# A change to a kernel

A Trainium2 kernel in raw Bass. Each change is traced through the code before it is run; then its result is given, and at the end why.

## The inputs

From the reference program:

~~~python
D_MODEL = 1024
BATCH = 1
SEQ = 256
DEPTH = 2
PLE_DIM = 256
D_FF = 2816
D_RNN = D_MODEL
RNN_BLOCKS = 16
RNN_BW = D_RNN // RNN_BLOCKS
CONV_W = 4
RG_C = 8.0
N_HEADS = 8
HEAD_DIM = 128
D_ATTN = N_HEADS * HEAD_DIM
Q_BLOCK = 128
N_IN = 2 * D_RNN + 3 * D_ATTN + N_HEADS + 2 * D_MODEL
EPS = 1e-6
GRID_W = 64
CTX_LEN = 256
CONV_WIDTH = 31
CONV_PAD = (CONV_WIDTH - 1) // 2
N_Q_HEADS = 16
N_KV_HEADS = 4
HEAD_DIM_2 = 64
WINDOW = 128
BLOCK = 128
ROPE_BASE = 10000.0
NORM_EPS = 1e-6
N_MOD = 9
N_CONV_LAYERS = (DEPTH + 1) // 2
N_ATTN_LAYERS = DEPTH // 2
Q_DIM = N_Q_HEADS * HEAD_DIM_2
KV_DIM = N_KV_HEADS * HEAD_DIM_2
_drawn_inputs = setup_inputs
def setup_inputs(seed=0):
    out = dict(first_inputs(seed))
    for name, value in second_inputs(seed + 1).items():
        if name != "x":
            out[name + "_2"] = value
    return out
def setup_inputs(seed=0):
    import zlib
    import numpy as np
    out = dict(_drawn_inputs(seed))
    spreads = {}
    factors = {'merge_b': 8.0,
     'rg_ba': 24.613,
     'rg_bx': 8.0,
     'q_norm': 5.802,
     'k_norm': 6.455,
     'ple_norm': 4.62,
     'ple_b_gate': 8.0,
     'conv_pw1_b_2': 8.0,
     'conv_dw_b_2': 5.441,
     'conv_ln_g_2': 2.688,
     'conv_ln_b_2': 7.131,
     'conv_pw2_b_2': 4.57,
     'attn_sink_2': 8.0}
    for name, (base, spread) in spreads.items():
        noise = np.random.default_rng([zlib.crc32(name.encode()), seed]).standard_normal(out[name].shape)
        drawn = base * np.exp(spread * noise) if base else spread * noise
        out[name] = __import__('jax').numpy.asarray(drawn.astype(out[name].dtype))
    for name, factor in factors.items():
        out[name] = (out[name] * factor).astype(out[name].dtype)
    return out
~~~

## The kernel

This version passes the check below. Parts that the changes do not touch are left out, as marked.

~~~python
import numpy as np
import concourse.bass as bass
from concourse import mybir
F32 = mybir.dt.float32
F32R = mybir.dt.float32r
ALU = mybir.AluOpType
ACT = mybir.ActivationFunctionType
AX_X = mybir.AxisListType.X
P = 128
T = 256
D = 1024
C = D // P
DEPTH = 2
# ... lines 14 to 33 left out
FFN_UNITS = 34
K_MIX, K_FFN2, K_PLE, K_LAYER = FFN_UNITS, FFN_UNITS + 40, 2 * FFN_UNITS + 40, 2 * FFN_UNITS + 48
K_SECOND = DEPTH * K_LAYER
K2_CONV, K2_PW2 = K_SECOND + FFN_UNITS, K_SECOND + FFN_UNITS + 8
K2_FFN2 = K2_PW2 + 4
K2_L1 = K2_FFN2 + FFN_UNITS
K2_KV = K2_L1 + FFN_UNITS
K2_Q, K2_WO, K2_FFN4 = K2_KV + 2, K2_KV + 6, K2_KV + 10
# ... lines 42 to 45 left out
FFN_STARTS = tuple(l * K_LAYER + j for l in range(DEPTH) for j in (0, K_FFN2)) + (K_SECOND, K2_FFN2, K2_L1, K2_FFN4)
MOD_UNITS = N_MOD * D // 256
BATCH = 4
ADDED_FFNS = (K_SECOND, K2_FFN2, K2_L1)
def batch_places():
    out = [tuple(l * K_LAYER + K_PLE + 2 * m for m in range(BATCH)) for l in range(DEPTH)] + [(K_SECOND,) * BATCH]
    for k, ends in zip(ADDED_FFNS, ((K2_CONV, K2_PW2, K2_FFN2), (K2_L1,), (K2_KV, K2_FFN4))):
# ... lines 53 to 61 left out
ENDS = (K2_CONV, K2_L1, K2_KV)
# ... lines 63 to 89 left out
RAW_OF_UNIT = {k: r for r, (k, i) in enumerate(RING) if i is None}
RAW_OF_MOD = {i: r for r, (k, i) in enumerate(RING) if i is not None}
class Unit:
    def __init__(self, k):
        self.k = k
        self.par = k % 2
        self.raw = RAW_OF_UNIT.get(k, 0)
        self.slot = self.raw % 4
    def later(self, by):
        return Unit(self.k + by)
    def last(self):
        return self.k >= K2_END
    def depth(self):
        if self.k < K_SECOND and self.k % K_LAYER >= K_PLE:
            return C if (self.k % K_LAYER - K_PLE) % 2 == 0 else PLE // P
        for first in FFN_STARTS:
            if first + FFN_UNITS - 4 <= self.k < first + FFN_UNITS:
                return GROUPS[2]
        return C
    def raw_full(self):
        return 32 * (self.raw // 4 + 1)
    def split_free(self, t):
        return 2 * self.k + t + 5
    def hi_done(self, t):
        return 2 * self.k + t + 1
    def lo_done(self, t):
        return 2 * self.k + t + 9
    def mm_done(self, t):
        return 2 * self.k + t + 9
    def banks_free(self):
        return self.k // 2 + 1
    def read_out(self):
        return self.k // 2 + 2
# ... lines 123 to 175 left out
def build(nc, A, out):
    off = [(nc.sbuf_base + 31) // 32 * 32]
    def sb(name, shape, dt=F32, at=None):
        size = 4 * int(np.prod(shape[1:]))
        where = off[0] if at is None else at
        if at is None:
# ... lines 182 to 185 left out
    with ctx:
        XX = sb("XX", [P, 2, C, T])
        Xx, Xc = XX[:, 0], XX[:, 1]
        Hh = sb("Hh", [P, 2, C, T], F32R)
        hh_ctx_at = off[0] - 4 * C * T
        Hl = sb("Hl", [P, 2, C, T], F32R)
# ... lines 192 to 222 left out
        Pp = sb("Pp", [P, 2, 512])
# ... lines 224 to 226 left out
        Rr = sb("Rr", [P, 512])
# ... lines 228 to 264 left out
        probs2 = ((Pp[:, 0, :], Pp[:, 1, :]), (Ss[:], Rr[:]))
# ... lines 266 to 272 left out
        ps = ctx.enter_context(nc.psum_tensor("ps", [P, 8, 512], F32))
        def sem(name):
            return ctx.enter_context(nc.semaphore(name))
        raw_full = [sem(f"raw_full{i}") for i in range(4)]
        hi_done, lo_done, mm_done = sem("hi_done"), sem("lo_done"), sem("mm_done")
        banks_free = [sem(f"banks_free{i}") for i in range(2)]
        par_in, tok_in, small_in, co_in = sem("par_in"), sem("tok_in"), sem("small_in"), sem("co_in")
        x_in = [sem(f"x_in{b}") for b in range(4)]
        zeroed, ones_there, turned, turned_out = sem("zeroed"), sem("ones_there"), sem("turned"), sem("turned_out")
        eps_there, lam_in, lam_exp, c_tanh, c_there, cs_zeroed = (
            sem(n) for n in ("eps_there", "lam_in", "lam_exp", "c_tanh", "c_there", "cs_zeroed"))
# ... lines 284 to 290 stand in the diff
        final_done = sem("final_done")
        ctx_sq, ctx_added, ctx_ss, ctx_std, ctx_root, sqg_done, sqg_mm, r9_there = (
            sem(n) for n in ("ctx_sq", "ctx_added", "ctx_ss", "ctx_std", "ctx_root", "sqg_done", "sqg_mm", "r9_there"))
        tanh_done, fh_done, f_done = sem("tanh_done"), sem("fh_done"), sem("f_done")
        cur_there, wgate_in, wf_in, rg_mm, rg_tanh, la_done, rg_exp, keep_done, root_done = (
            sem(n) for n in ("cur_there", "wgate_in", "wf_in", "rg_mm", "rg_tanh", "la_done", "rg_exp",
                             "keep_done", "root_done"))
        gelu_sq, gelu_arg, gelu_tanh = sem("gelu_sq"), sem("gelu_arg"), sem("gelu_tanh")
        qk_sq, qk_ss, qk_std = sem("qk_sq"), sem("qk_ss"), sem("qk_std")
        f_mm, f_in, f_abs = sem("f_mm"), sem("f_in"), sem("f_abs")
        y_done, yh_done, ya_done = sem("y_done"), sem("yh_done"), sem("ya_done")
        wfh_done, wfs_there, low_there, rq_there, dneg_there, bc_done, qkn_done, s_done, nmax_done, exp_done, pn_done, tr_done, pt_done, pv_done, oh_done, \
            o_done = (sem(n) for n in ("wfh_done", "wfs_there", "low_there", "rq_there", "dneg_there", "bc_done", "qkn_done", "s_done", "nmax_done", "exp_done",
                                       "pn_done", "tr_done", "pt_done", "pv_done", "oh_done", "o_done"))
        r_done = sem("r_done")
        mp_done, mh_done, m_done = sem("mp_done"), sem("mh_done"), sem("m_done")
        p_in, p_turned, pth_done, p_there = (
            sem(n) for n in ("p_in", "p_turned", "pth_done", "p_there"))
        mod_added, half_added, sqh_done = sem("mod_added"), sem("half_added"), sem("sqh_done")
        mod_mm, mod_copied, mod_turned, mod_kept, ro_in = (
            sem(n) for n in ("mod_mm", "mod_copied", "mod_turned", "mod_kept", "ro_in"))
        u_done, taps4_mm, blocks_there, dw_mm = (sem(n) for n in ("u_done", "taps4_mm", "blocks_there", "dw_mm"))
        u_written = sem("u_written")
        shifted_in = [sem(f"shifted_in{i}") for i in range(2)]
        shifted_in_act = [sem(f"shifted_in_act{i}") for i in range(2)]
        last_in, last_in_act = sem("last_in"), sem("last_in_act")
        cv_done, mu_mm, cen_done, csq_done, var_mm, mean_there, var_there, mb_done, cstd_done, z_done, zp_done, zh_done, z_there = (
            sem(n) for n in ("cv_done", "mu_mm", "cen_done", "csq_done", "var_mm", "mean_there", "var_there", "mb_done", "cstd_done",
                             "z_done", "zp_done", "zh_done", "z_there"))
        rot_mm, rot_done, dup_mm, dup_done, sink_mm, sink_done = (
            sem(n) for n in ("rot_mm", "rot_done", "dup_mm", "dup_done", "sink_mm", "sink_done"))
        r2_done = sem("r2_done")
        s2_done, nm2_done, e2_done, pn2_done, tr2_done, pt2_done, pv2_done, oh2_done, o2_done = (
            sem(n) for n in ("s2_done", "nm2_done", "e2_done", "pn2_done", "tr2_done", "pt2_done", "pv2_done",
                             "oh2_done", "o2_done"))
        out_mm, out_copied, stored = sem("out_mm"), sem("out_copied"), sem("stored")
        def bank(u, t, n=512):
# ... lines 328 to 334 left out
        def u_group(slot, g, r):
            return upad[32 * g:32 * g + 32, slot].rearrange("p s c -> p (s c)")[:, r:r + ROW]
        def shifted_row(slot, r):
            return shifted[32 * r:32 * r + 32, slot, :, :, :].rearrange("p g s c -> p g (s c)")[:, :, 0:ROW]
        def rot_bank(i):
            return (4, 5, 4, 6, 7)[i]
        def twice(ap):
            return ap.rearrange("p (s n) -> p s n", s=1).to_broadcast([P, 2, ap.shape[1]])
        def conv_bank(j):
# ... lines 344 to 349 stand in the diff
            return w[:, 0:kc_n, P * t:P * t + P]
        def sums_at(b):
            return sums_of[ON_DVE.index(b) % 2]
        def squares_of(i, n, on_pe=False):
            if n == T:
                return Tt[:, i % 2 if on_pe else min(i, 1), :].rearrange("p (s t n) -> p s t n", s=1, t=2)
            return (Pp if i == 0 else Tt)[:].rearrange("p s (t n) -> p s t n", t=2)
        def quarter(ap, g, n):
            return ap[:, g // 2, P * (g % 2):P * (g % 2) + P] if n > T else ap[:, 0, T // 4 * g:T // 4 * (g + 1)]
# ... lines 359 to 362 left out
        def unscaled(norm):
            return (Hh, Hl) if norm % 4 == 3 else (Fh, Fl)
        def inverse_root(norm):
            return Rr[:, T:2 * T] if norm % 4 == 3 else Ss[:, T:2 * T]
# ... lines 367 to 373 left out
        mod_rows = Rr[:, T:2 * T]
        block = ctx.enter_context(nc.Block())
        @block.sync
        def _(sp):
# ... lines 378 to 405 left out
            def wait_for_slot(u):
# ... lines 407 to 409 left out
                if i is None:
# ... lines 411 to 501 left out
            load_ffn(K_SECOND, A["ffn1_wi_2"][0], A["ffn1_wo_2"][0])
# ... lines 503 to 533 left out
            for i, j in enumerate((4, 5, 0, 1, 2, 3)):
                load_cols(Unit(K2_KV + i), A["attn_w_qkv_2"][0], 256 * j)
# ... lines 536 to 547 left out
        def _(pe):
# ... lines 549 to 562 left out
            def value_products(u, kc):
                for t in range(4):
                    tok = slice((t % 2) * P, (t % 2) * P + P)
                    o = ps[:, 2 * u.par + t // 2, (t % 2) * T:(t % 2 + 1) * T]
                    nc.tensor.matmul(o, Hh[:, t // 2, kc, tok], wh[:, u.par, kc, :], start=(kc == 0 and t % 2 == 0), stop=False,
                                     skip_group_check=True)
                    nc.tensor.matmul(o, Hl[:, t // 2, kc, tok], wh[:, u.par, kc, :], start=False, stop=False,
                                     skip_group_check=True)
                    mm = nc.tensor.matmul(o, Hh[:, t // 2, kc, tok], wl[:, u.par, kc, :], start=False, stop=(kc == C - 1),
# ... lines 572 to 574 left out
            def high_then_low(u, xh, xl, n, kc, low_ready):
# ... lines 576 to 579 left out
                low_ready(kc)
# ... lines 581 to 584 left out
            def two_units(u, xh, xl, n, ready, behind, after_first=None, second=None, low_ready=None):
                v = u.later(1)
                def chunk(w, kc):
                    for t in range(2):
                        mm = three_products(w, xh, xl, n, kc, t)
                        if kc == C - 1:
                            mm.then_inc(mm_done, 1)
                pe.wait_ge(lo_done, u.lo_done(1))
                pe.wait_ge(banks_free[u.par], u.banks_free())
                for kc in range(C + behind):
                    if kc < C:
                        ready(kc)
                        if low_ready is not None:
                            high_then_low(u, xh, xl, n, kc, low_ready)
                        else:
                            chunk(u, kc)
                    if kc == C - 1 and after_first is not None:
                        after_first()
                    if kc == behind:
                        pe.wait_ge(lo_done, v.lo_done(1))
                        pe.wait_ge(banks_free[v.par], v.banks_free())
                    if kc >= behind:
                        (second or chunk)(v, kc - behind)
            def linear(u, xh, xl, n, kc_n=C, ready=None, tiles=(0, 1), together=True, between={}):
                def products(kc, t):
                    return three_products(u, xh, xl, n, kc, t, kc_n)
                if ready is not None and len(tiles) == 2 and together:
# ... lines 612 to 622 left out
                for t in tiles:
# ... lines 624 to 626 left out
                    for kc in range(kc_n):
                        if t * C + kc in between:
                            between[t * C + kc]()
                        if ready is not None and t == 0:
                            ready(kc)
                        mm = products(kc, t)
                    mm.then_inc(mm_done, 1)
            def part(buf, n, s=0):
                if n == T:
                    return lambda kc: buf[:, s, kc, :]
# ... lines 637 to 642 stand in the diff
                                          start=start, stop=stop)
                return mm
            def sums(norm, last, n):
                if not last:
                    pe.wait_ge(sqa_done, 2 * (norm - 4 * DEPTH - 2) + 2)
                for t in range(2):
                    if last and t == 0:
                        pe.wait_ge(sqh_done, norm - 4 * DEPTH - 1)
                    elif last:
# ... lines 652 to 663 left out
                    mm = sum_rows(7, Gb[:, 2 * (j % 2) + t:2 * (j % 2) + t + 1, :], T, j == 0 and t == 0, j == 3 and t == 1)
                mm.then_inc(ss_done if j == 3 else sqg_mm, 1)
            def spread_row(b, s, at):
                for g in range(4):
                    one_row = ident[:, 32 * g:32 * g + 1].to_broadcast([P, P])
                    mm = nc.tensor.matmul(ps[:, b, s * T + T // 4 * g:s * T + T // 4 * (g + 1)], one_row, Rr[:, at:at + T // 4],
                                          start=True, stop=True)
                return mm
            def spread_roots(b, count, n):
                pe.wait_ge(rs_done, count)
                for g in range(4):
# ... lines 675 to 680 stand in the diff
                    u = ModUnit(b, m)
                    if m == 0:
                        if b == 0:
                            pe.wait_ge(c_there, 1)
                        else:
                            pe.wait_ge(mod_kept, b)
                    pe.wait_ge(raw_full[u.slot], u.raw_full())
                    for kc in range(C):
                        j = kc % 4
# ... lines 690 to 713 left out
            def norm_sums(norm, n, after):
# ... lines 715 to 722 left out
                spread_roots(4, number(norm), n)
# ... lines 724 to 735 left out
            def norm_between(norm, sums_at=4, spread_at=7):
# ... lines 737 to 741 left out
                def spread_norm():
                    if norm in (0, 4):
                        keep_busy(6, 8 if norm == 0 else 5)
                    spread_roots(4, number(norm), T)
                return {sums_at: last_sum, spread_at: spread_norm}
            def ffn(k, fi, hn, n, after, next_stage=None, norm=None):
                for g, units in groups_of(k):
                    held = GROUPS[g]
                    for j, (kind, i, u) in enumerate(units):
                        if kind == "G" and norm is None and g == 0 and i < 2:
# ... lines 752 to 759 stand in the diff
                            first = g == 0 and i == 0
                            if first and norm == 0:
                                linear(u, part(uh, n, 1), part(ul, n, 1), n, ready=u_ready(norm), together=False,
                                       between=norm_between(0, 12, 15))
                            else:
                                linear(u, part(uh, n, 1), part(ul, n, 1), n, ready=u_ready(norm) if first else None,
                                       between=norm_between(norm) if first else {})
                        elif kind == "G":
                            linear(u, part(Hh, n), part(Hl, n), n)
                        else:
# ... lines 770 to 772 left out
                            linear(u, part(Fh, n), part(Fl, n), n, held, ready if i == 0 else None)
# ... lines 774 to 799 left out
                if next_stage is None:
# ... lines 801 to 804 left out
                    spread_roots(4, number(after), n)
# ... lines 806 to 830 left out
            for l in range(DEPTH):
# ... lines 832 to 834 left out
                for m in range(3):
                    linear(Unit(k + m), part(uh, T, 1), part(ul, T, 1), T, ready=u_ready(l * 4 + 1) if m == 0 else None,
                           between=norm_between(l * 4 + 1) if m == 0 else {})
                for m in range(3, M_QK):
                    linear(Unit(k + m), part(Hh, T), part(Hl, T), T, ready=h_ready(l) if m == 3 else None)
# ... lines 840 to 842 left out
                    for kc in range(C):
                        nc.tensor.matmul(ps[0:HEADS, 4, 0:T], wfs[:, 0, kc, :], Hh[:, 0, kc, :], start=(kc == 0), stop=False)
                        nc.tensor.matmul(ps[0:HEADS, 4, 0:T], wfs[:, 0, kc, :], Hl[:, 0, kc, :], start=False, stop=False)
                        mm = nc.tensor.matmul(ps[0:HEADS, 4, 0:T], wfs[:, 1, kc, :], Hh[:, 0, kc, :], start=False,
# ... lines 847 to 868 left out
                def values_unit(hp, between):
                    u = Unit(k + M_V + hp)
                    for t in range(2):
# ... lines 872 to 877 left out
                        for kc in range(C):
                            o = bank(u, t, T)
                            nc.tensor.matmul(o, Hh[:, 0, kc, tok], wh[:, u.par, kc, :], start=(kc == 0), stop=False)
                            nc.tensor.matmul(o, Hl[:, 0, kc, tok], wh[:, u.par, kc, :], start=False, stop=False)
                            mm = nc.tensor.matmul(o, Hh[:, 0, kc, tok], wl[:, u.par, kc, :], start=False,
# ... lines 883 to 925 left out
                for i in range(8):
                    gates(i)
                    linear(Unit(k + M_QK + i), part(Hh, T), part(Hl, T), T)
# ... lines 929 to 952 left out
                for j in range(4):
                    u = Unit(k + M_GB + j)
                    linear(u, part(Hh, T), part(Hl, T), T, tiles=(0,))
                    step_middle(1 + j)
                    linear(u, part(Hh, T), part(Hl, T), T, tiles=(1,))
                    step_end(1 + j)
                for j in range(4):
                    u = Unit(k + M_RNN + j)
                    linear(u, part(Fh, T), part(Fl, T), T, ready=ya_ready if j == 0 else None, tiles=(0,))
                    step_middle(5 + j)
                    linear(u, part(Fh, T), part(Fl, T), T, tiles=(1,))
# ... lines 964 to 968 left out
                for j in range(4):
                    linear(Unit(k + M_ATT + j), part(Fh, T, 1), part(Fl, T, 1), T, ready=o_ready if j == 0 else None,
# ... lines 971 to 973 left out
                for j in range(4):
                    linear(Unit(k + M_WO + j), part(Hh, T, 1), part(Hl, T, 1), T, ready=m_ready if j == 0 else None)
# ... lines 976 to 979 left out
                for j in range(4):
# ... lines 981 to 983 left out
                    linear(u, part(Hh, T, 1), part(Hl, T, 1), T, ready=u_ready(l * 4 + 3) if j == 0 else None,
# ... lines 985 to 988 left out
                    linear(u.later(1), part(Hh, T), part(Hl, T), T, PLE // P)
# ... lines 990 to 998 left out
            b = BATCH_AT[K_SECOND]
# ... lines 1000 to 1003 left out
            pe.wait_ge(rs_done, 10)
            spread_row(4, 0, T // 2).then_inc(rb_done, 1)
            spread_row(7, 0, 0).then_inc(rb_done, 1)
            modulation(b, (2,))
            ffn(K_SECOND, 4, 2, 512, 10, K2_CONV)
# ... lines 1009 to 1043 left out
            for j in range(C):
                linear(Unit(K2_CONV + j), part(Hh, 512), part(Hl, 512), 512, ready=h_ready(3) if j == 0 else None)
# ... lines 1046 to 1063 left out
            for g in range(4):
                one_row = ident[:, 32 * g:32 * g + 1].to_broadcast([P, P])
                mm = nc.tensor.matmul(ps[:, 6, P * g:P * g + P], one_row, Rr[:, P:2 * P], start=True, stop=True)
# ... lines 1067 to 1074 left out
            two_units(Unit(K2_PW2), part(Fh, 512), part(Fl, 512), 512, z_ready, 1, low_ready=z_low_ready)
            linear(Unit(K2_PW2 + 2), part(Fh, 512), part(Fl, 512), 512)
            linear(Unit(K2_PW2 + 3), part(Fh, 512), part(Fl, 512), 512)
            norm_sums(11, 512, K2_FFN2)
            ffn(K2_FFN2, 5, 4, 512, 12, K2_L1)
            ffn(K2_L1, 6, 5, 512, 13, K2_KV)
            pe.wait_ge(ro_in, 16)
            def rotate(i, src):
                ue = Unit(K2_KV if i == 0 else K2_Q + i - 1)
                pe.wait_ge(banks_free[ue.par], ue.read_out())
                if i >= 2:
                    pe.wait_ge(rot_done, i - 1)
                nc.tensor.matmul(two(ps[:, rot_bank(i), :]), ro[:, RO_ROT:RO_ROT + P], src, start=True, stop=True) \
# ... lines 1088 to 1094 stand in the diff
                def rotate_last(j=j):
                    rotate(j, q_tiles(j - 1))
                def two_keys(j=j):
                    if j == 1:
                        pe.wait_ge(rot_done, 1)
                    for kv in range(2 * j - 2, 2 * j):
                        if kv >= 2:
                            pe.wait_ge(dup_done, kv - 1)
                        nc.tensor.matmul(ps[:, 6 + kv % 2, :], ro[:, RO_DUP + P * (kv % 2):RO_DUP + P * (kv % 2 + 1)],
                                         kraw[:, kv // 2, :], start=True, stop=True).then_inc(dup_mm, 1)
                if j < 3:
                    linear(Unit(K2_Q + j), part(Hh, T), part(Hl, T), T,
# ... lines 1107 to 1148 left out
            linear(Unit(K2_Q + 3), part(Hh, T), part(Hl, T), T, between={C + 2: first_scores, 2 * C - 1: rotate_third})
# ... lines 1150 to 1169 left out
            for j in range(4):
                linear(Unit(K2_WO + j), part(Fh, T), part(Fl, T), T, ready=o2_ready if j == 0 else None,
# ... lines 1172 to 1183 left out
        def _(act):
# ... lines 1185 to 1207 left out
            def squares(norm_i, i, n, u=None):
                if i == 3:
                    root_table()
                if u is not None:
                    act.wait_ge(banks_free[u.par], u.read_out())
                on_pe = summed_on_pe(norm_i)
                if i >= 2 and on_pe:
                    act.wait_ge(sqm_done, 3 * norm_i + (i - 1))
                elif i >= 2:
                    act.wait_ge(sqa_done, 2 * (norm_i - 4 * DEPTH - 2) + (i - 1))
# ... lines 1218 to 1221 left out
            def last_squares(norm_i, n, u):
                root_table()
                dst = squares_of(3, n)
                for t in range(2):
                    if t == 0:
                        act.wait_ge(half_added, norm_i - 4 * DEPTH - 1)
                        act.wait_ge(sqa_done, 2 * (norm_i - 4 * DEPTH - 2) + 2)
# ... lines 1229 to 1232 left out
            def unscaled_high(norm_i, i):
                uh, gain = unscaled(norm_i)[0], gain_of(norm_i)
                for t in range(2):
                    kc = 2 * i + t
                    ins = nc.scalar.activation(uh[:, 1, kc, :], Xx[:, kc, :], ACT.Copy, scale=gain(kc))
                ins.then_inc(uh_done, 1)
            def last_add(norm_i, i, u):
                hi(u.later(2), 0)
                if i == 3:
                    squares(norm_i, i, T, u)
                    unscaled_high(norm_i, i)
                    hi(u.later(2), 1)
                else:
                    hi(u.later(2), 1)
                    squares(norm_i, i, T, u)
                    unscaled_high(norm_i, i)
            def deferred_norm(norm_i):
                act.wait_ge(ss_done, norm_i + 1)
                nc.scalar.activation(Rr[:, 0:T // 4], ps[:, 4, 0:T // 4], ACT.Sqrt, bias=eps[:, 0:1], scale=1.0 / D) \
                    .then_inc(std_done, 1)
                if norm_i == 4 * DEPTH - 1:
                    act.wait_ge(ctx_ss, 1)
                    nc.scalar.activation(Rr[:, T // 4:T // 2], ps[:, 6, 0:T // 4], ACT.Sqrt, bias=eps[:, 0:1], scale=1.0 / D) \
                        .then_inc(ctx_std, 1)
                if norm_i % 2 == 0:
# ... lines 1258 to 1260 left out
                act.wait_ge(rb_done, number(norm_i))
                nc.scalar.activation(inverse_root(norm_i), ps[:, 4, 0:T], ACT.Copy).then_inc(r_there, 1)
            def norm(norm_i, n, with_h=None, shift=None, after=None):
                act.wait_ge(ss_done, norm_i + 1)
                nc.scalar.activation(Rr[:, 0:n // 4], ps[:, 4, 0:n // 4], ACT.Sqrt, bias=eps[:, 0:1], scale=1.0 / D) \
                    .then_inc(std_done, 1)
                if with_h is None:
                    tanh_table()
                    return
                if norm_i > 4 * DEPTH + 1:
                    hi(Unit(after + 1), 1)
                norm_parts(n, with_h, shift, after)
            def norm_parts(n, with_h, shift, after):
                for kc in range(C):
                    for s in range(n // T):
                        act.wait_ge(hp_done, parts_before(with_h) + n // T * kc + s + 1)
                        src = Pp[:, kc % 2, s * T:(s + 1) * T]
                        nc.scalar.activation(Hh[:, s, kc, :], src, ACT.Identity, bias=shift(kc, s)).then_inc(hh_done, 1)
                copy_modulation(BATCH_AT[after])
                if after in FFN_STARTS:
                    silu_table()
                else:
                    tanh_table()
            def ffn(k, fi, n, after, norm=None):
                for g, units in groups_of(k):
                    for j, (kind, i, u) in enumerate(units):
# ... lines 1287 to 1300 left out
                        if u.k in P_HIGH_AT:
                            act.wait_ge(p_turned, P_HIGH_AT[u.k] + 1)
                            nc.scalar.activation(Hh[:, 0, 0:2, :], two(ps[:, 7, :]), ACT.Copy).then_inc(pth_done, 1)
# ... lines 1304 to 1310 left out
                        if kind == "G" and norm is not None:
# ... lines 1312 to 1322 left out
                        if kind == "G":
                            act.wait_ge(banks_free[u.par], u.read_out())
                            dst = Fh[:, 0, i, :] if n == T else Fh[:, 0:2, i, :]
                            src = Pp[:, u.par, 0:n] if n == T else two(Pp[:, u.par, :])
# ... lines 1327 to 1349 left out
            for l in range(DEPTH):
# ... lines 1351 to 1355 left out
                def mix_high(i):
                    act.wait_ge(mixp_done, l * 4 + (i + 1))
                    nc.scalar.activation(Hh[:, 0, 2 * i:2 * i + 2, :], two(Pp[:, i % 2, :]), ACT.Copy).then_inc(mixh_done, 1)
                def y_high(jp):
                    act.wait_ge(y_done, l * 4 + (jp + 1))
                    nc.scalar.activation(Fh[:, 0, 2 * jp:2 * jp + 2, :], two(Pp[:, jp % 2, :]), ACT.Copy).then_inc(yh_done, 1)
# ... lines 1362 to 1374 left out
                def gelu(u, j):
# ... lines 1376 to 1385 left out
                    nc.scalar.activation(Tt[:, u.par, :], Pp[:, u.par, :], ACT.Tanh, scale=GELU_C) \
# ... lines 1387 to 1406 left out
                for j in range(8):
# ... lines 1408 to 1411 left out
                    nc.scalar.activation(Rr[:, 0:T], ps[:, 6 + j % 2, 0:T], ACT.Tanh, scale=0.5,
                                         bias=half[:, R_BA + j:R_BA + j + 1])
                    nc.scalar.activation(Rr[:, T:2 * T], ps[:, 6 + j % 2, T:2 * T], ACT.Tanh, scale=0.5,
# ... lines 1415 to 1418 left out
                    nc.scalar.activation(Pp[:, j % 2, 0:T], Ss[:, 0:T], ACT.Tanh).then_inc(rg_exp, 1)
# ... lines 1420 to 1468 left out
                for j in range(4):
# ... lines 1470 to 1473 left out
                    nc.scalar.activation(Hh[:, 1, 2 * j:2 * j + 2, :], two(Pp[:, j % 2, :]), ACT.Copy) \
# ... lines 1475 to 1481 left out
                for j in range(4):
# ... lines 1483 to 1486 left out
                    for t in range(2):
                        r = R_PLEB + 2 * j + t
                        a = Pp[:, j % 2, t * T:(t + 1) * T]
# ... lines 1490 to 1510 left out
            def shift(l, i):
# ... lines 1512 to 1514 left out
            nc.scalar.activation(Rr[:, T // 2:3 * T // 4], Rr[:, T // 2:3 * T // 4], ACT.Sqrt, bias=eps[:, 0:1], scale=1.0 / D) \
                .then_inc(std_done, 1)
            nc.scalar.activation(Rr[:, 0:T // 4], Rr[:, 0:T // 4], ACT.Sqrt).then_inc(std_done, 1)
            hi(Unit(K_SECOND + 1), 1)
            norm_parts(512, 2, shift(0, 0), K_SECOND)
            ffn(K_SECOND, 4, 512, 10)
            norm(10, 512, 3, shift(0, 1), after=K2_CONV)
# ... lines 1522 to 1552 left out
            nc.scalar.activation(Rr[:, 0:P], Rr[:, 0:P], ACT.Sqrt, bias=eps[:, 0:1]).then_inc(cstd_done, 1)
            silu_table()
            copy_modulation(BATCH_AT[K2_PW2])
            for kc in range(C):
                gain, bias = (par[:, 2, r + kc:r + kc + 1] for r in (R_LNG, R_LNB))
                act.wait_ge(z_done, kc + 1)
                nc.scalar.activation(Fh[:, 0:2, kc, :], QK[:, :, kc, :], ACT.Silu, scale=gain, bias=bias).then_inc(zh_done, 1)
                if kc >= 2:
                    act.wait_ge(z_there, kc - 1)
                nc.scalar.activation(two(Pp[:, kc % 2, :]), QK[:, :, kc, :], ACT.Silu, scale=gain, bias=bias).then_inc(zp_done, 1)
# ... lines 1563 to 1572 left out
            norm(11, 512, 4, shift(0, 2), after=K2_FFN2)
            ffn(K2_FFN2, 5, 512, 12)
            norm(12, 512, 5, shift(1, 0), after=K2_L1)
            ffn(K2_L1, 6, 512, 13)
            norm(13, 512, 6, shift(1, 1), after=K2_KV)
# ... lines 1578 to 1581 left out
            for j in range(6):
                if j < 5:
                    hi(Unit(K2_KV + j + 2), 0)
                if j >= 3:
                    query_copy(j - 3)
                if j < 5:
                    hi(Unit(K2_KV + j + 2), 1)
# ... lines 1589 to 1620 left out
            norm(14, T, 7, shift(1, 2), after=K2_FFN4)
# ... lines 1622 to 1629 left out
        def _(dve):
# ... lines 1631 to 1634 left out
            def stt(o, in0, scalar, in1, op0, op1):
                return V.scalar_tensor_tensor(out=o, in0=in0, scalar=scalar, in1=in1, op0=op0, op1=op1)
# ... lines 1637 to 1639 left out
                dve.wait_ge(hi_done, u.hi_done(t))
                n = u.depth()
                V.tensor_tensor(tile_of(wl[:, u.par], t, n), tile_of(raw[:, u.slot], t, n),
                                tile_of(wh[:, u.par], t, n).bitcast(F32), ALU.subtract).then_inc(lo_done, 1)
            def stream(u):
                lo(u.later(2), 0)
                lo(u.later(2), 1)
            def rms(norm_i, n, next_unit=None):
                dve.wait_ge(std_done, norm_i + 1)
# ... lines 1649 to 1655 stand in the diff
                for s in range(n // T):
                    ins = V.tensor_tensor(acc[:, s], acc[:, s], new[:, s], ALU.add)
                ins.then_inc(sqa_done, 1)
            def unscaled_low(norm_i, i):
                dve.wait_ge(uh_done, 4 * norm_i + (i + 1))
                (uh, ul), gain = unscaled(norm_i), gain_of(norm_i)
                for t in range(2):
                    kc = 2 * i + t
                    ins = stt(ul[:, 1, kc, :], Xx[:, kc, :], gain(kc), uh[:, 1, kc, :].bitcast(F32), ALU.mult, ALU.subtract)
                ins.then_inc(u_there, 1)
            def patch_low(l):
                dve.wait_ge(pth_done, l + 1)
                V.tensor_tensor(Hl[:, 0, 0:2, :], two(ps[:, 7, :]), Hh[:, 0, 0:2, :].bitcast(F32), ALU.subtract) \
                    .then_inc(p_there, 1)
            def deferred_norm(norm_i):
                dve.wait_ge(std_done, norm_i + 1)
                V.reciprocal(Rr[:, 0:T // 4], Rr[:, 0:T // 4]).then_inc(rs_done, 1)
                if norm_i == 4 * DEPTH - 1:
                    dve.wait_ge(ctx_std, 1)
# ... lines 1675 to 1685 stand in the diff
                for kc in range(C):
                    for s in range(n // T):
                        dve.wait_ge(hh_done, parts_before(hn) + n // T * kc + s + 1)
                        p, h = Pp[:, kc % 2, s * T:(s + 1) * T], Hh[:, s, kc, :].bitcast(F32)
                        ins = stt(Hl[:, s, kc, :], p, shift(kc, s), h, ALU.add, ALU.subtract)
                    ins.then_inc(h_done, 1)
                    if kc == 1 and next_unit is not None:
                        lo(next_unit, 1)
                    if kc + 1 < C:
                        product(kc + 1)
            def scale_const(l, i):
                r = R_NORM + (3 * l + i) * C
                for s in range(2):
                    stt(S1[:, i, :, s], MOD[:, l, (3 * i + 1) * C:(3 * i + 2) * C, s], 1.0, par[:, 2, r:r + C],
# ... lines 1700 to 1718 left out
            def add_modulation(b, m, h):
# ... lines 1720 to 1724 left out
                for kc in range(4 * h, 4 * h + 4):
                    for s in range(2):
# ... lines 1727 to 1729 left out
                        else:
                            ins = stt(acc[:, m, s, :], r, c, acc[:, m, s, :], ALU.mult, ALU.add)
# ... lines 1732 to 1735 left out
            def ffn(k, fi, n, after, gate=None, norm=None):
                for g, units in groups_of(k):
                    for j, (kind, i, u) in enumerate(units):
# ... lines 1739 to 1751 left out
                        if u.k == K_SECOND + 3:
                            dve.wait_ge(rb_done, 10)
                            for kc in range(C):
                                stt(Xx[:, kc, :], Xx[:, kc, :], par[:, 2, R_FINAL + kc:R_FINAL + kc + 1], ps[:, 7, 0:T], ALU.mult,
# ... lines 1756 to 1768 left out
                        if kind == "G" and norm is not None:
# ... lines 1770 to 1780 left out
                            V.tensor_tensor(Pp[:, u.par, 0:n], Ss[:, 0:n], bank(u, 1, n), ALU.mult) \
# ... lines 1782 to 1784 left out
                            V.tensor_tensor(Fl[:, 0, i, :], Pp[:, u.par, 0:n], Fh[:, 0, i, :].bitcast(F32), ALU.subtract) \
                                .then_inc(f_done, 1)
                            continue
                        if last and i == 3 and gate is not None:
# ... lines 1789 to 1795 left out
                        if kind == "G":
# ... lines 1797 to 1801 left out
                            V.tensor_tensor(Pp[:, u.par, 0:n], Tt[:, u.par, 0:n], bank(u, 1, n), ALU.mult) \
                                .then_inc(banks_free[u.par], 1)
                        elif gate is None:
                            dve.wait_ge(mm_done, u.mm_done(1))
                            x = Xx[:, 2 * i:2 * i + 2, :]
                            stt(x, pair(u), 0.5, x, ALU.mult, ALU.add).then_inc(banks_free[u.par], 1)
# ... lines 1808 to 1815 left out
                        if kind == "G":
                            dve.wait_ge(fh_done, done + (i + 1))
                            if n == T:
                                o, p, h = Fl[:, 0, i, :], Pp[:, u.par, 0:n], Fh[:, 0, i, :]
                            else:
                                o, p, h = Fl[:, 0:2, i, :], two(Pp[:, u.par, :]), Fh[:, 0:2, i, :]
                            V.tensor_tensor(o, p, h.bitcast(F32), ALU.subtract).then_inc(f_done, 1)
            def add_tile(u, t, kc, n, gate):
                for s in range(n // T):
                    x = (Xx, Xc)[s][:, kc, :]
                    ins = stt(x, ps[:, 2 * u.par + t, s * T:(s + 1) * T], gate(kc, s), x, ALU.mult, ALU.add)
# ... lines 1827 to 1854 left out
            def log1p_terms(z2, acc, odd):
                for j in odd:
                    stt(acc, acc, 2.0 / j, z2, ALU.add, ALU.mult)
                    dve.drain()
            def log1p_end(o, acc):
                stt(o, acc, 2.0, o, ALU.add, ALU.mult)
# ... lines 1861 to 1891 left out
            def start_modulation():
                dve.wait_ge(c_tanh, 1)
                stt(tiny[:, 48:64], tiny[:, 32:48], 1.0, par[:, 2, R_C:R_C + 16], ALU.add, ALU.mult)
# ... lines 1895 to 1899 left out
            def lam_step(l, j):
# ... lines 1901 to 1913 left out
                else:
                    log1p_end(o, acc)
                    stt(o, neg, 0.0, o, ALU.max, ALU.add)
                    dve.drain()
                    V.tensor_scalar(lam, o, -4.0, None, ALU.mult)
            for l in range(DEPTH):
# ... lines 1920 to 1925 left out
                def mix_product(i):
                    for t in range(2):
                        kc = 2 * i + t
                        ins = stt(Pp[:, i % 2, t * T:(t + 1) * T], Xx[:, kc, :], cur[:, R_MIX + kc:R_MIX + kc + 1], r,
                                  ALU.mult, ALU.mult)
                    ins.then_inc(mixp_done, 1)
                def mix_low(i):
                    dve.wait_ge(mixh_done, l * 4 + (i + 1))
                    V.tensor_tensor(Hl[:, 0, 2 * i:2 * i + 2, :], two(Pp[:, i % 2, :]), Hh[:, 0, 2 * i:2 * i + 2, :].bitcast(F32),
                                    ALU.subtract).then_inc(h_done, 2)
                def conv_unit(u, j):
                    lo(u.later(2), 0)
                    dve.wait_ge(mm_done, u.mm_done(1))
                    for s in range(4):
                        for t in range(2):
# ... lines 1941 to 1945 left out
                            else:
                                ins = stt(Xc[:, kc, s:T], bank(u, t, T - s), tap, Xc[:, kc, s:T], ALU.mult, ALU.add)
# ... lines 1948 to 1951 left out
                def gelu(u, j):
# ... lines 1953 to 1963 left out
                    V.tensor_tensor(two(Pp[:, u.par, :]), two(Ss[:]), pair(u), ALU.mult).then_inc(gelu_arg, 1)
                    lo(u.later(2), 1)
                    dve.wait_ge(gelu_tanh, l * 4 + (j + 1))
                    stt(Gb[:, 2 * j:2 * j + 2, :], two(Tt[:, u.par, :]), 1.0, pair(u), ALU.add, ALU.mult) \
# ... lines 1968 to 1996 left out
                for j in range(8):
# ... lines 1998 to 2000 left out
                    stt(Xc[:, j, :], Rr[:, T:2 * T], 1.0, Xc[:, j, :], ALU.add, ALU.mult)
                    V.tensor_scalar(Ss[:, 0:T], Rr[:, 0:T], 1.0, cur[:, R_LAM + j:R_LAM + j + 1], ALU.add, ALU.mult) \
# ... lines 2003 to 2010 left out
                    stt(keep[:, j, :], Ss[:, T:2 * T], 1.0, Pp[:, j % 2, 0:T], ALU.add, ALU.mult) \
# ... lines 2012 to 2021 left out
                def recurrence(jp):
# ... lines 2023 to 2025 left out
                    stt(Xc[:, a, :], Xc[:, a, :], 0.5, keep[:, a, :], ALU.mult, ALU.mult)
# ... lines 2027 to 2030 left out
                    V.tensor_tensor(two(Pp[:, jp % 2, :]), Xc[:, a, :], Gb[:, a, :], ALU.mult).then_inc(y_done, 1)
                def recurrence_low(jp):
                    dve.wait_ge(yh_done, l * 4 + (jp + 1))
                    a = slice(2 * jp, 2 * jp + 2)
                    V.tensor_tensor(Fl[:, 0, a, :], two(Pp[:, jp % 2, :]), Fh[:, 0, a, :].bitcast(F32), ALU.subtract) \
                        .then_inc(ya_done, 1)
                stt(fa, fz, 0.0, fa, ALU.min, ALU.subtract)
# ... lines 2038 to 2048 left out
                stt(dlow, two(fz), -1.0, dhigh.bitcast(F32), ALU.mult, ALU.subtract).then_inc(dneg_there, 1)
# ... lines 2050 to 2059 left out
                for st in range(HEADS + 1):
# ... lines 2061 to 2078 left out
                    if st >= 5:
# ... lines 2080 to 2082 left out
                        stt(ga, ga, 1.0, pair(u), ALU.add, ALU.mult).then_inc(banks_free[u.par], 1)
# ... lines 2084 to 2093 left out
                for j in range(4):
# ... lines 2095 to 2099 left out
                    stt(two(Ss[:]), Gb[:, 2 * j:2 * j + 2, :], 1.0, pair(u), ALU.add, ALU.mult) \
                        .then_inc(banks_free[u.par], 1)
                    dve.drain()
                    stt(two(Pp[:, j % 2, :]), two(Ss[:]), 2.0, gateA[:, 2 * j:2 * j + 2, :], ALU.mult, ALU.add) \
# ... lines 2104 to 2106 left out
                    V.tensor_tensor(Hl[:, 1, 2 * j:2 * j + 2, :], two(Pp[:, j % 2, :]),
                                    Hh[:, 1, 2 * j:2 * j + 2, :].bitcast(F32), ALU.subtract).then_inc(m_done, 1)
                for j in range(4):
# ... lines 2110 to 2115 left out
                    stt(x, pair(u), 0.25, x, ALU.mult, ALU.add).then_inc(banks_free[u.par], 1)
# ... lines 2117 to 2126 left out
                for j in range(4):
# ... lines 2128 to 2130 left out
                    V.tensor_tensor(two(Pp[:, j % 2, :]), pair(u), r2, ALU.mult).then_inc(banks_free[u.par], 1)
# ... lines 2132 to 2135 left out
                    stt(two(Ss[:]), two(Pp[:, j % 2, :]), 1.0, pair(u), ALU.add, ALU.mult)
                    dve.drain()
                    x = Xx[:, 2 * j:2 * j + 2, :]
                    stt(x, two(Ss[:]), 0.5, x, ALU.mult, ALU.add).then_inc(banks_free[u.par], 1)
# ... lines 2140 to 2151 left out
            def gain(i):
                return lambda kc, s: S1[:, i, kc, s:s + 1]
            def gate(i):
                return lambda kc, s: G1[:, i, kc, s:s + 1]
            def shift(l, i):
# ... lines 2157 to 2159 left out
            root8, root89 = Rr[:, 0:T // 4], Rr[:, T // 2:3 * T // 4]
# ... lines 2161 to 2171 left out
            V.tensor_tensor(root89, root89, root8, ALU.mult).then_inc(rs_done, 2)
            lo(Unit(K_SECOND + 1), 0)
            dve.wait_ge(turned_out, 8)
            dve.wait_ge(rb_done, 9)
            norm_parts(512, 2, lambda kc, s: S1[:, 0, kc, 1:2] if s else tiny[:, 48 + kc:49 + kc], shift(0, 0), Unit(K_SECOND + 1))
# ... lines 2177 to 2181 left out
            ffn(K_SECOND, 4, 512, 10, gate(0))
            norm(10, 512, 3, gain(1), shift(0, 1), Unit(K2_CONV + 1))
# ... lines 2184 to 2207 left out
            for j in range(C):
# ... lines 2209 to 2216 left out
                stt(pb[:, :, PAD:PAD + T], two(Tt[:, u.par, :]), 1.0, two(Ss[:]), ALU.add, ALU.mult).then_inc(u_done, 1)
# ... lines 2218 to 2222 left out
                for tap in range(QUAD * PE_QUADS[j], TAPS):
                    i = tap - QUAD * PE_QUADS[j]
                    w = par[:, 3 + tap // 16, (tap % 16) * 8 + j:(tap % 16) * 8 + j + 1]
                    acc, src = two(Pp[:, i % 2, :]), pb[:, :, tap:tap + T]
# ... lines 2227 to 2230 left out
                    elif i == 1:
                        stt(acc, src, w, two(centre[:]), ALU.mult, ALU.add)
                    else:
                        stt(acc, src, w, acc, ALU.mult, ALU.add)
# ... lines 2235 to 2240 left out
                V.tensor_tensor(QK[:, :, j, :], two(Pp[:, 0, :]), two(Pp[:, 1, :]), ALU.add)
# ... lines 2242 to 2249 left out
            V.tensor_scalar(Rr[:, P:2 * P], ps[:, 6, 0:P], 1.0 / D, None, ALU.mult)
            dve.drain()
            V.tensor_tensor(Ss[:, 0:P], Rr[:, P:2 * P], Rr[:, P:2 * P], ALU.mult)
            dve.drain()
            stt(Rr[:, 0:P], ps[:, 7, 0:P], 1.0 / D, Ss[:, 0:P], ALU.mult, ALU.subtract).then_inc(var_there, 1)
# ... lines 2255 to 2257 left out
            V.reciprocal(Rr[:, 0:P], Rr[:, 0:P]).then_inc(rs_done, 1)
# ... lines 2259 to 2262 left out
            dve.wait_ge(rb_done, 12)
            def z_of(kc):
                V.tensor_tensor(QK[:, :, kc, :], QK[:, :, kc, :], two(ps[:, 7, :]), ALU.mult).then_inc(z_done, 1)
            def z_low(kc):
                dve.wait_ge(zp_done, kc + 1)
                V.tensor_tensor(Fl[:, 0:2, kc, :], two(Pp[:, kc % 2, :]), Fh[:, 0:2, kc, :].bitcast(F32), ALU.subtract) \
# ... lines 2269 to 2292 left out
            norm(11, 512, 4, gain(2), shift(0, 2), Unit(K2_FFN2 + 1))
            ffn(K2_FFN2, 5, 512, 12, gate(2))
            norm(12, 512, 5, gain(0), shift(1, 0), Unit(K2_L1 + 1))
            ffn(K2_L1, 6, 512, 13, gate(0))
            norm(13, 512, 6, gain(1), shift(1, 1), Unit(K2_KV + 1))
# ... lines 2298 to 2300 left out
            def rotated(i, tiles, across=Ss[:], along=Rr[:]):
# ... lines 2302 to 2307 left out
            u = Unit(K2_KV)
# ... lines 2309 to 2318 left out
            keep_modulation(BATCH_AT[K2_KV])
# ... lines 2320 to 2336 left out
            def largest2(v):
# ... lines 2338 to 2347 left out
                stt(tiny[:, c + 4:c + 6], tiny[:, 32:34], -1.0, sinks[:, 2 * p:2 * p + 2], ALU.mult, ALU.add).then_inc(nm2_done, 1)
# ... lines 2349 to 2387 left out
            norm(14, T, 7, gain(2), shift(1, 2), Unit(K2_FFN4 + 1))
            ffn(K2_FFN4, 7, T, 15, gate(2))
            rms(15, T)
            for kc in range(C):
                stt(Xx[:, kc, :], Xx[:, kc, :], par[:, 2, R_FING + kc:R_FING + kc + 1], ps[:, 4, 0:T], ALU.mult, ALU.mult) \
# ... lines 2393 to 2410 left out
~~~

## The check

Each version is built for the chip and then run in the instruction-level simulator with its race detector on. The run must end, and the outputs must be finite and agree with the reference within bounds. A version can fail by a data race, a semaphore race, a deadlock, NaN or inf, wrong values, a read of memory that it has not written, or a refusal by the build. The simulator fills memory that was never written with NaN and refuses most reads of bytes that still belong to an earlier tile. The race detector takes semaphore waits and drains, with what follows from them, as order. Queue order serves between TensorE's matmuls and transposes, except in the row-tile case below; on another engine it does not order a compute instruction's write after an earlier compute instruction's read, whatever the distance. It also counts as data races, when nothing orders them, two engines on one PSUM bank and 32-partition quadrant, reads included; two matmuls from different row tiles of one tiling mode into one bank and quadrant; and two Pool instructions in which different Q7 cores both read or both write the same 16 partitions, the cores being counted from each operand's start partition. A wait on an engine's compute instruction covers its earlier compute instructions. Most reads of SBUF or PSUM bytes last written under another tensor's name are refused, padding included.

## Change 1, to the kernel above

~~~diff
--- before.py
+++ after.py
@@ -284,7 +284,7 @@
         sqa_done, sqm_done = sem("sqa_done"), sem("sqm_done")
         gain_in, uh_done, u_there, r_there, a_done, ple_tanh = (
             sem(n) for n in ("gain_in", "uh_done", "u_there", "r_there", "a_done", "ple_tanh"))
-        rs_done, rb_done = sem("rs_done"), sem("rb_done")
+        rs_done, rb_half, rb_done = sem("rs_done"), sem("rb_half"), sem("rb_done")
         sq_done, ss_done, std_done, hp_done, hh_done, h_done = (
             sem(n) for n in ("sq_done", "ss_done", "std_done", "hp_done", "hh_done", "h_done"))
         mixp_done, mixh_done = sem("mixp_done"), sem("mixh_done")
@@ -344,6 +344,8 @@
             return 0 if j == C - 1 else 4 + j % 2
         def parts_before(hn):
             return 2 * C * (min(hn, 7) - DEPTH)
+        def spreads_halved(norm):
+            return 1 if norm == 10 else norm - 8
         def number(norm):
             return norm + 2 if isinstance(norm, int) and norm > 10 else norm + 1
         def tile_of(w, t, kc_n=C):
@@ -637,6 +639,8 @@
                 return lambda kc: buf[:, 0:2, kc, :]
             def h_ready(norm):
                 return lambda kc: pe.wait_ge(h_done, norm * C + (kc + 1))
+            def hh_ready(norm, n):
+                return lambda kc: pe.wait_ge(hh_done, parts_before(norm) + n // T * (kc + 1))
             def sum_rows(b, ap, n, start, stop):
                 for g in range(4):
                     mm = nc.tensor.matmul(ps[32 * g:32 * g + 32, b, 0:n // 4], ones[:, 0:32], quarter(ap, g, n),
@@ -675,6 +679,8 @@
                     one_row = ident[:, 32 * g:32 * g + 1].to_broadcast([P, P])
                     mm = nc.tensor.matmul(ps[:, b, n // 4 * g:n // 4 * (g + 1)], one_row, Rr[:, 0:n // 4], start=True,
                                           stop=True)
+                    if g == 1 and n > T:
+                        mm.then_inc(rb_half, 1)
                 mm.then_inc(rb_done, 1)
             def modulation(b, ms):
                 for m in ms:
@@ -752,8 +758,8 @@
                             if i == 0:
                                 def last_member():
                                     modulation(BATCH_AT[K_SECOND], (3,))
-                                two_units(u, part(Hh, n), part(Hl, n), n, h_ready(hn), 2,
-                                          after_first=last_member if k == K_SECOND else None)
+                                two_units(u, part(Hh, n), part(Hl, n), n, hh_ready(hn, n), 2,
+                                          after_first=last_member if k == K_SECOND else None, low_ready=h_ready(hn))
                                 turn_modulation(BATCH_AT[k])
                         elif kind == "G" and norm is not None:
                             uh, ul = unscaled(norm)
@@ -1088,7 +1094,8 @@
                     .then_inc(rot_mm, 1)
             def q_tiles(i):
                 return Qb[:, 2 * i:2 * i + 2, :]
-            two_units(Unit(K2_KV), part(Hh, 512), part(Hl, 512), 512, h_ready(6), 2, second=value_products)
+            two_units(Unit(K2_KV), part(Hh, 512), part(Hl, 512), 512, hh_ready(6, 512), 2, second=value_products,
+                      low_ready=h_ready(6))
             turn_modulation(BATCH_AT[K2_KV])
             rotate(0, kraw[:, :, 0:T])
             for j in range(4):
@@ -1649,7 +1656,10 @@
                 V.reciprocal(Rr[:, 0:n // 4], Rr[:, 0:n // 4]).then_inc(rs_done, 1)
                 if next_unit is not None:
                     lo(next_unit, 1)
-                dve.wait_ge(rb_done, number(norm_i))
+                if n > T:
+                    dve.wait_ge(rb_half, spreads_halved(norm_i))
+                else:
+                    dve.wait_ge(rb_done, number(norm_i))
             def add_squares(norm_i, i, n):
                 dve.wait_ge(sq_done, norm_i * 4 - 4 + (i + 1))
                 acc, new = squares_of(0, n), squares_of(i, n)
@@ -1675,11 +1685,13 @@
                     V.reciprocal(Rr[:, T // 4:T // 2], Rr[:, T // 4:T // 2]).then_inc(ctx_root, 1)
             def norm(norm_i, n, hn, gain, shift, next_unit=None):
                 rms(norm_i, n, next_unit)
-                norm_parts(n, hn, gain, shift)
-            def norm_parts(n, hn, gain, shift, next_unit=None):
+                norm_parts(n, hn, gain, shift, whole=number(norm_i))
+            def norm_parts(n, hn, gain, shift, next_unit=None, whole=None):
                 def product(kc):
                     for s in range(n // T):
                         x = (Xx, Xc)[s]
+                        if kc == 0 and s == 1 and whole is not None:
+                            dve.wait_ge(rb_done, whole)
                         stt(Pp[:, kc % 2, s * T:(s + 1) * T], x[:, kc, :], gain(kc, s), ps[:, 4, s * T:(s + 1) * T],
                             ALU.mult, ALU.mult).then_inc(hp_done, 1)
                 product(0)
~~~

### Trace

1. The hunks, in order.
 - Hunk 1 allocates one more semaphore, `rb_half`.
 - Hunk 2 adds `spreads_halved(norm)`: 1 for norm 10, otherwise norm - 8.
 - Hunk 3 adds `hh_ready(norm, n)`, a PE wait on `hh_done`.
 - Hunk 4 makes `spread_roots` increment `rb_half` at g == 1 when n > T. It touches bank b and reads Rr[:, 0:n // 4].
 - Hunk 5 makes the first G pair of an FFN without a deferred norm gate on `hh_ready`, with `low_ready=h_ready(hn)`. It touches Hh, Hl and banks 0 to 3.
 - Hunk 6 does the same for the K2_KV pair.
 - Hunk 7 makes `rms` wait on `rb_half` for n > T, and on `rb_done` otherwise.
 - Hunk 8 adds `whole` to DVE `norm_parts`; the `rb_done` wait moves to kc == 0, s == 1.

2. Hunks 1 and 2: do the `rb_half` values match the increments?
 - The 512-wide norms are 10, 11, 12 and 13. `spreads_halved` gives 1, 3, 4, 5.
 - The gap at 2 needs one more halved spread between norms 10 and 11. `number` has the same gap: norm 10 maps to 11 and norm 11 to 13, and the convolution's normalization waits `dve.wait_ge(rb_done, 12)`, reading bank 7.
 - If that spread is made by `spread_roots(7, ..., 512)`, it supplies the second increment. The line lies in 1067 to 1074, left out. The constants agree with that reading.
 - Norm 10 itself does not depend on it. The opening spread of the second part is made by `spread_row` calls, which do not touch `rb_half`, so the first increment is norm 10's own.

3. Hunk 3: do the `hh_done` thresholds match ACT's increments?
 - ACT's `norm_parts` increments once per (kc, s): 16 per 512-wide norm. `parts_before(2)` = 2 * 8 * 0 = 0.
 - For hn 2, kc 0 waits for 2, kc 3 for 8 and kc 7 for 16. Each is the count after both halves of that kc.
 - For hn 6 the base is 64: kc 0 waits for 66, kc 7 for 80.
 - For hn 7 with n = T, the base is 80 and the waits run from 81 to 88, one per kc.
 - DVE uses the same arithmetic: `parts_before(hn) + n // T * kc + s + 1`. The wait covers Hh[:, 0:2, kc, :].

4. Hunks 5 and 6: can PE read Hl before DVE writes it?
 - `two_units` runs `ready(kc)` and then `high_then_low(u, xh, xl, n, kc, low_ready)`, whose printed line `low_ready(kc)` sits between its two groups of products.
 - The product lines themselves are left out, so which operands precede that line is not shown. Its name and its existing use at K2_PW2 with `z_ready` and `z_low_ready` fit high products first.
 - For the trailing unit at kc = 2, `(second or chunk)(v, 0)` reads Hl of kc 0, already covered by `low_ready(0)` on the same PE queue. At kc = 8 and 9 it reads kc 6 and 7, covered by `low_ready(7)` at the latest.
 - `value_products` reads Hh and Hl at kc - 2, covered the same way.
 - Progress: ACT needs `hp_done` from DVE, and DVE needs `hh_done` from ACT. Neither waits on these PE products within the loop in the printed lines, so the earlier PE start adds no cycle there.
 - PE accumulates into banks 0 to 3, while DVE reads the spread root in bank 4. These hunks bring no shared bank.

5. Hunk 4 at norm 10, by hand, with n = 512 and b = 4.
 - The call is `spread_roots(4, number(norm), n)`. Each matmul writes `ps[:, b, n // 4 * g:n // 4 * (g + 1)]`.
 - g = 0 writes bank 4 columns 0 to 127 and g = 1 columns 128 to 255; g = 1 then increments `rb_half` to 1. g = 2 writes 256 to 383 and g = 3 writes 384 to 511; g = 3 increments `rb_done` to 11.
 - A bank holds 512 fp32 values, so all four outputs are in bank 4, on all 128 partitions and therefore all four quadrants.
 - Each matmul has `start=True`. That clears has_written bits, not data, so columns 0 to 255 keep their values. The values are not in danger by that route.

6. Hunks 7 and 8 at norm 10, on DVE.
 - After `V.reciprocal(...)` increments `rs_done` and `lo(next_unit, 1)` runs, `dve.wait_ge(rb_half, spreads_halved(norm_i))` waits for 1. It passes when g = 1 completes.
 - Then `norm_parts` calls `product(0)`. At s = 0 the guard `if kc == 0 and s == 1 and whole is not None` is false, so no wait is made.
 - The `stt` reads `ps[:, 4, s * T:(s + 1) * T]`, bank 4 columns 0 to 255 on all 128 partitions.
 - The wait for `rb_done` 11 comes only before s = 1, after that `stt` has been issued.

7. Does anything keep PE's g = 2 and g = 3 away from that read?
 - PE issues them straight after g = 1, with no wait between: the loop body holds only the matmul and the increment.
 - DVE's read is ordered after g = 1 only. `rb_half` reaching 1 says nothing of g = 2 or g = 3, which follow it in PE's queue.
 - PE does not wait for `hp_done` there either, so the order is missing in both directions.
 - The columns are disjoint, but the Trainium skill's page on PSUM says a TensorE write and a VectorE read in one bank and quadrant at once raise a collision even at disjoint columns, and asks that guards be by bank × quadrant. The check counts exactly this pair as a data race.
 - Before the change, waiting on `rb_done` 11 put the read after g = 3. That order is gone for s = 0.

8. The other places.
 - Norms 11, 12 and 13 repeat the pattern: four 128-column matmuls into bank 4, and the s = 0 read after the second.
 - The first 512-wide normalization goes to `norm_parts` directly after `dve.wait_ge(rb_done, 9)`, with `whole` left at None. Its spread is not halved, and nothing changes there.
 - Norms 14 and 15 have n = T, take the `rb_done` branch, and are unaffected.
 - Rr[:, 0:128] is read by g = 2 and g = 3 while DVE proceeds, but the s = 0 product writes Pp, not Rr, so no conflict arises in SBUF.

9. Weighing. The `hh_done` gating holds on the printed lines, and the `rb_half` counts fit, subject to the left-out convolution spread, which comes only after norm 10. The first fault to be met is at norm 10: DVE's s = 0 product reads bank 4 while PE's g = 2 and g = 3 may still be writing the same bank and quadrants, with no semaphore between them. No schedule supplies the missing order, so the race detector is expected to report a data race there, a PSUM bank conflict, ahead of any effect on values.

Verdict before the run: it fails with a data race (chance of passing: 3 in 100).

### Result

The version failed with a data race.

~~~text
PsumBankConflict: PSUM bank conflict (core 0): DVE READ(ps) and the earlier PE WRITE(ps) both use PSUM bank 4, partitions 0-31, and nothing orders them: the earlier instruction is PE instruction #13211 and engine DVE is only synchronized with PE instructions through #13209.
Prior Instruction I-16079 :  PE Matmult out=[dt.float32@ps_set+2432:[[4096, 128], [1, 128]]] in=[dt.float32@Rr_76_set:[[512, 128], [1, 128]], dt.float32@co_81_set+96:[[432, 128], [0, 128]]] start_tensor_calc=True stop_tensor_calc=True tile_size=(128, 128) tile_position=(0, 0)  update:S[rb_done]++1
Current Instruction I-31267 : DVE TensorScalarPtr wait:S[rb_half]>=1 out=[dt.float32@Pp_74_set:[[1024, 128], [1, 256]]] in=[dt.float32@XX_49_set:[[4096, 128], [1, 256]], dt.float32@S1_90_set+16:[[48, 128], [1, 1]], dt.float32@ps_set+2048:[[4096, 128], [1, 256]]] op0=AluOpType.mult reverse0=False op1=AluOpType.mult reverse1=False apply_transpose=False is_tensor_scalar_addr=False is_scalar_tensor_tensor=True is_tensor_tensor_scan=False negate_second_output=False  update:S[hp_done]++1
~~~

## Trying a fix

Step 7 found this: `wait:S[rb_half]>=1` covers PE only through #13209, while #13211, the `rb_done` matmul, may still be writing bank 4 as DVE reads `ps_set+2048`. A repair can order all four writes before the first product; waiting in `rms` cures norms 10 to 13 and needs no other bank.

~~~diff
--- before.py
+++ after.py
@@ -1657,8 +1657,5 @@
                 if next_unit is not None:
                     lo(next_unit, 1)
-                if n > T:
-                    dve.wait_ge(rb_half, spreads_halved(norm_i))
-                else:
-                    dve.wait_ge(rb_done, number(norm_i))
+                dve.wait_ge(rb_done, number(norm_i))
             def add_squares(norm_i, i, n):
                 dve.wait_ge(sq_done, norm_i * 4 - 4 + (i + 1))
~~~

The `rb_done` wait puts g = 2 and g = 3 before every DVE read of bank 4, as in the passing kernel. PE still starts its high products on `hh_done`. The `rb_half` increments and the `whole` wait remain but are inert. The residual risk is in the early start: the left-out lines of `high_then_low` now also serve n = T at `K2_FFN4`. The `hh_done` counts, 0, 64 and 80 as bases, agree with DVE's own, so a pass is likely. Chance of passing: 88 in 100.

The patched version passed the check.

The run confirms that the four writes now precede the first product at norms 10 to 13, in the simulator; the patched version was not run on a chip. The patch cures the fault but gives up the half-spread part: `rb_half` is still incremented and nothing waits on it. Ordering all four writes before the first product was not the only possible repair: g = 2 and g = 3 could write another bank, if one is free then, with the s = 1 products reading there. The `hh_done` gating stays and passed along with it. What `high_then_low` does at n = T rests on left-out lines.

## Why change 1 failed

The rule is from the Trainium skill's page on PSUM: two engines on one bank and 32-partition quadrant at the same time collide, even at disjoint columns. Before the change, `dve.wait_ge(rb_done, number(norm_i))` in `rms` stood ahead of the first read at norms 10 to 13.

A chip is exposed too: the page reports `PSUM_COLLISION` and mostly wrong data for colliding readers. Whether these accesses overlap in time there was not run.

The trace in hindsight. Step 7 decided it, and steps 5 and 6 gave the exact pair that the message names, at norm 10.

Step 2 rested on a guess about the left-out convolution spread. Neither run shown here tests that guess: the first stopped at norm 10, and in the patched version nothing waits on `rb_half`. Step 4 rested on the left-out product lines; the patched version keeps the early start on `hh_done` and passes, which settles it for the simulator.

To carry over. When a change moves a wait on PSUM results earlier, to a signal partway through a run of matmuls, list the matmuls issued after that signal and check that each one that writes a bank and quadrant the reader touches is ordered before or after the read by a wait; disjoint columns are not enough.
